# A change to a kernel

A Trainium2 kernel in raw Bass. Each change is traced through the code before it is run; then its result is given, and at the end why.

## The inputs

From the reference program:

~~~python
D_MODEL = 1024
BATCH = 1
SEQ = 256
DEPTH = 2
HEAD_DIM = 64
BLOCK_Q = 128
ROPE_THETA = 10000.0
RMS_EPS = 1e-6
NEG_INF = -1e30
D_FF = 2816
NSA_HEADS = 8
NSA_KV_HEADS = 2
CMP_BLOCK = 32
CMP_STRIDE = 16
CMP_HIDDEN = 256
SLC_BLOCK = 64
N_SELECT = 16
NSA_WINDOW = 512
FORCE_SCORE = 1e9
SWA_HEADS = 8
SWA_KV_HEADS = 2
SWA_WINDOW = 128
FOX_HEADS = 8
MLA_HEADS = 8
MLA_Q_RANK = 256
MLA_KV_RANK = 128
MLA_NOPE_DIM = 64
MLA_ROPE_DIM = 32
MLA_V_DIM = 64
NSA_Q_COLS = NSA_HEADS * HEAD_DIM
NSA_KV_COLS = NSA_KV_HEADS * HEAD_DIM
NSA_GATE_COLS = 3 * NSA_HEADS
SWA_Q_COLS = SWA_HEADS * HEAD_DIM
SWA_KV_COLS = SWA_KV_HEADS * HEAD_DIM
EVEN_SPLITS = (NSA_Q_COLS,) + (NSA_KV_COLS,) * 6 + (NSA_GATE_COLS, SWA_Q_COLS, SWA_KV_COLS, SWA_KV_COLS)
EVEN_IN_COLS = sum(EVEN_SPLITS)
EVEN_OUT_COLS = NSA_Q_COLS + SWA_Q_COLS
FOX_COLS = FOX_HEADS * HEAD_DIM
ODD_SPLITS = (FOX_COLS, FOX_COLS, FOX_COLS, FOX_HEADS, MLA_Q_RANK, MLA_KV_RANK, MLA_ROPE_DIM)
~~~

The reference program's inputs, by name, type and shape:

~~~text
x: float32 [1, 256, 1024]
l0_ffn1_norm: float32 [1024]
l0_ffn1_w_gate: float32 [1024, 2816]
l0_ffn1_w_up: float32 [1024, 2816]
l0_ffn1_w_down: float32 [2816, 1024]
l0_mix_norm: float32 [1024]
l0_w_in: float32 [1024, 2072]
l0_nsa_gate_b: float32 [24]
l0_nsa_q_norm: float32 [64]
l0_nsa_kc_norm: float32 [64]
l0_nsa_ks_norm: float32 [64]
l0_nsa_kw_norm: float32 [64]
l0_cmp_pos_k: float32 [32, 64]
l0_cmp_pos_v: float32 [32, 64]
l0_cmpk_w1: float32 [2048, 256]
l0_cmpk_w2: float32 [256, 64]
l0_cmpv_w1: float32 [2048, 256]
l0_cmpv_w2: float32 [256, 64]
l0_swa_q_norm: float32 [64]
l0_swa_k_norm: float32 [64]
l0_swa_sinks: float32 [8]
l0_w_out: float32 [1024, 1024]
l0_ffn2_norm: float32 [1024]
l0_ffn2_w_gate: float32 [1024, 2816]
l0_ffn2_w_up: float32 [1024, 2816]
l0_ffn2_w_down: float32 [2816, 1024]
l1_ffn1_norm: float32 [1024]
l1_ffn1_w_gate: float32 [1024, 2816]
l1_ffn1_w_up: float32 [1024, 2816]
l1_ffn1_w_down: float32 [2816, 1024]
l1_mix_norm: float32 [1024]
l1_w_in: float32 [1024, 1960]
l1_fox_f_bias: float32 [8]
l1_fox_q_norm: float32 [64]
l1_fox_k_norm: float32 [64]
l1_mla_q_a_norm: float32 [256]
l1_mla_w_q_b: float32 [256, 768]
l1_mla_kv_a_norm: float32 [128]
l1_mla_w_kv_b: float32 [128, 1024]
l1_mla_q_norm: float32 [96]
l1_mla_k_norm: float32 [96]
l1_w_out: float32 [1024, 1024]
l1_ffn2_norm: float32 [1024]
l1_ffn2_w_gate: float32 [1024, 2816]
l1_ffn2_w_up: float32 [1024, 2816]
l1_ffn2_w_down: float32 [2816, 1024]
~~~

## The kernel

This version passes the check below. Parts that the changes do not touch are left out, as marked.

~~~python
from contextlib import ExitStack
import numpy as np
import concourse.bass as bass
from concourse import mybir
F32 = mybir.dt.float32
F32R = mybir.dt.float32r
BF16 = mybir.dt.bfloat16
ALU = mybir.AluOpType
ACT = mybir.ActivationFunctionType
AX = mybir.AxisListType
P = 128
SEQ = 256
NT = SEQ // P
D = 1024
DC = D // P
# ... lines 16 to 18 left out
HD = 64
EPS = 1e-6
BIG = 1e30
NCMP = 15
CMPH = 256
CB, CS = 32, 16
UNIT = 2048
# ... lines 26 to 40 stand in the diff
U_END = 4 * FFN_UNITS + M0_UNITS + M1_UNITS
NORM_FFN = [0, 2, 3, 5]
NORM_M0, NORM_M1 = 1, 4
T_ID, T_TRI, T_CAUSAL, T_BAND = 0, 128, 384, 512
# ... lines 45 to 54 left out
COLS = {}
# ... lines 56 to 60 left out
    _at += _w
COLS_W = _at
# ... lines 63 to 75 stand in the diff
        def sem(name):
            return ctx.enter_context(nc.semaphore(name))
# ... lines 78 to 80 left out
        place = [base]
        def at(name, shape, dt=F32, offset=None):
            size = int(np.prod(shape[1:])) * (2 if dt == BF16 else 4)
            here = place[0] if offset is None else offset
            if offset is None:
                place[0] = here + (size + 31) // 32 * 32
# ... lines 87 to 94 stand in the diff
        h_lo = at("h_lo", [P, DC, SEQ], F32R)
        a_at = place[0]
        a_hi = at("a_hi", [P, 2, 2, SEQ], F32R)
        a_lo = at("a_lo", [P, 2, 2, SEQ], F32R)
        tab = at("tab", [P, T_COLS])
# ... lines 100 to 111 left out
        ident = tab[:, T_ID:T_ID + P]
# ... lines 113 to 117 left out
        place[0] = arena
# ... lines 119 to 133 left out
        place[0] = p_at
# ... lines 135 to 139 left out
        flat = at("flat", [P, 2, CS, 30])
        glog = at("glog", [P, NT * 24])
        gden1 = at("gden1", [P, NT * 24])
        kcv = at("kcv", [NCMP, 256])
# ... lines 144 to 147 left out
        place[0] = flat_at
        hid = at("hid", [P, 2, 2, 30])
# ... lines 150 to 155 stand in the diff
        nat1 = [at(f"nat1_{i}", [P, NT, 256]) for i in range(4)]
        sq1 = at("sq1", [P, NT, 4 * 96])
# ... lines 158 to 160 left out
        place[0] = m_at
# ... lines 162 to 164 left out
        kT = [at(f"kT{i}", [P, 2, SEQ]) for i in range(3)]
        vN = [at(f"vN{i}", [P, NT, 2 * HD]) for i in range(3)]
        rope_q = [at(f"rope_g{i}", [P, NT, P]) for i in range(5)]
        nsink = at("nsink", [P, 8])
        gate = at("gate", [P, NT * 24])
        pcT = at("pcT", [NCMP, 8, SEQ], offset=h_at)
        place[0] = m_at
        qmT = at("qmT", [96, 8, SEQ])
        kmT = at("kmT", [96, 8, SEQ])
# ... lines 174 to 179 stand in the diff
        fl = at("fl", [P, 16])
        lf = at("lf", [P, NT, 8])
        vm = at("vm", [P, NT, 8, HD])
        kr = at("kr", [P, NT, 32])
# ... lines 184 to 186 left out
        oB_hi = at("oB_hi", [P, 4, SEQ], F32R, offset=h_at + 8 * SEQ * 4)
        oB_lo = at("oB_lo", [P, 4, SEQ], F32R, offset=h_at + 12 * SEQ * 4)
        oA_hi = at("oA_hi", [P, 4, SEQ], F32R, offset=a_at)
        oA_lo = at("oA_lo", [P, 4, SEQ], F32R, offset=a_at + 4 * SEQ * 4)
# ... lines 191 to 197 stand in the diff
        x_loaded = [sem(f"x_loaded{t}") for t in range(NT)]
        ident_loaded = sem("ident_loaded")
        par_loaded = sem("par_loaded")
        rows_loaded = sem("rows_loaded")
        raw_loaded = [sem(f"raw_loaded{i}") for i in range(RAW)]
        hi_ready = sem("hi_ready")
        lo_ready = sem("lo_ready")
        unit_done = sem("unit_done")
# ... lines 206 to 224 left out
        nat_ready = sem("nat_ready")
        hsq_done = sem("hsq_done")
        hss_done = sem("hss_done")
        hrs_ready = sem("hrs_ready")
        hn_ready = sem("hn_ready")
        rot2_ready = sem("rot2_ready")
        rot_ready = sem("rot_ready")
# ... lines 232 to 239 stand in the diff
        ksq_done = sem("ksq_done")
        kss_done = sem("kss_done")
# ... lines 242 to 251 left out
        glog_ready = sem("glog_ready")
        gexp_ready = sem("gexp_ready")
# ... lines 254 to 268 left out
        f_abs = sem("f_abs")
        f_ln = sem("f_ln")
        lf_ready = sem("lf_ready")
        dt_done = sem("dt_done")
        dt_ready = sem("dt_ready")
# ... lines 274 to 284 left out
        def row(name):
            c, w = ROWS[name]
            return rows[:, c:c + w]
# ... lines 288 to 311 left out
        def _(sp):
# ... lines 313 to 321 left out
            def ffn(f):
                u0 = U_FFN[f]
                def gate_up(u, us, c0):
                    for n, w in enumerate((gates[f], ups[f])):
                        load(u + n, slot(us + n, UNIT, STEP), w[:, :, bass.ds(c0, STEP)]).then_inc(raw_loaded[(us + n) % RAW], 16)
                gate_up(u0, u0, 0)
                with sp.Fori(0, (NSTEP - 1) // 2) as i:
                    for half in range(2):
                        us = u0 + 2 + 3 * half
                        gate_up(6 * i + us, us, (2 * i + 1 + half) * STEP)
                        load(6 * i + (us + 2), slot(us + 2, UNIT, D), downs[f][:, bass.ds((2 * i + half) * 2, 2), :])\
                            .then_inc(raw_loaded[(us + 2) % RAW], 16)
                u = u0 + FFN_UNITS - 1
                load(u, slot(u, UNIT, D), downs[f][:, 2 * NSTEP - 2:2 * NSTEP, :]).then_inc(raw_loaded[u % RAW], 16)
            def mixer(u0, w_in, spans, others, w_out, order):
# ... lines 337 to 342 left out
                for n, (src, inner) in enumerate(parts):
                    u = u0 + n
                    load(u, slot(u, src.shape[1] * inner, inner), src).then_inc(raw_loaded[u % RAW], 16)
            ffn(0)
            w1k, w1v = (A[n].rearrange("(c p) n -> p c n", p=P) for n in ("l0_cmpk_w1", "l0_cmpv_w1"))
            mixer(U_M0, A["l0_w_in"], M0_COLS,
                  [(3 + 2 * m + n, (w1[:, 8 * n:8 * n + 8, :], CMPH)) for m, w1 in enumerate((w1k, w1v)) for n in range(2)],
                  A["l0_w_out"], range(4))
            ffn(1)
            ffn(2)
            mixer(U_M1, A["l1_w_in"], M1_COLS,
# ... lines 354 to 362 left out
        def _(pool):
            steps = [0]
            def link(ins):
                steps[0] += 1
                ins.then_inc(g_step, 1)
                pool.wait_ge(g_step, steps[0])
# ... lines 369 to 396 left out
            def compressed_keys():
                pool.wait_ge(kcv_ready, 1)
                nc.gpsimd.tensor_tensor(kc2[:, :], kcv[:, 0:P], kcv[:, 0:P], ALU.mult).then_inc(ksq_done, 1)
                pool.wait_ge(kss_done, 1)
                inverse_rms(srs[:, 3, :], ssq2[:, 3, :], ssq[:, 3, :], HD, 2, krs_ready, parts=NCMP)
# ... lines 402 to 430 left out
        def _(act):
            def split(u, us, size=UNIT, i=0):
                s = us % RAW
                act.wait_ge(raw_loaded[s], 32 * i + (16 * ((u - s) // RAW) + 16))
# ... lines 435 to 440 stand in the diff
                elif u0 + n < U_END:
                    split(u0 + n, u0 + n)
            steps = [0]
            def link(ins):
                steps[0] += 1
                ins.then_inc(a_step, 1)
                act.wait_ge(a_step, steps[0])
            def norm(m):
# ... lines 449 to 457 left out
                for c in range(DC):
                    if c % 2 == 0:
                        act.wait_ge(xT_ready, 4 * m + c // 2 + 1)
                    src = ps[:, 6 + c // 2 % 2, (c % 2) * SEQ:(c % 2 + 1) * SEQ]
# ... lines 462 to 528 left out
            def copy_T(job_bank, dst):
                nc.scalar.activation(dst, ps[:, job_bank, :], ACT.Copy).then_inc(hT_ready, 1)
            def mixer0():
# ... lines 532 to 537 left out
                def rows_out(n):
                    u, bank, h, rope, value = M0_CHAINS[n]
                    act.wait_ge(unit_done, u0 + u + 1)
                    src = ps[:, bank, :].rearrange("p (t n) -> p t n", t=NT)
                    if n >= 2:
                        act.wait_ge(rot_ready, n - 1)
                    ins = nc.scalar.activation(nat[n % 2][:, :, 0:h * HD], src[:, :, 0:h * HD], ACT.Copy)
                    if value is not None:
# ... lines 546 to 555 stand in the diff
                rows_out(1)
                t_evac(0)
                t_evac(1)
                w_split(7)
                w_split(8)
                t_evac(2)
                t_evac(3)
# ... lines 563 to 576 stand in the diff
                nc.scalar.activation(kcT[:, :, 0:NCMP], ps[:, 7, 0:32].rearrange("p (g c) -> p g c", g=2)[:, :, 0:NCMP],
                                     ACT.Copy).then_inc(kcT_ready, 1)
# ... lines 579 to 584 left out
                nc.scalar.activation(lc[:, :, :, 0:NCMP].rearrange("p t h c -> p (t h) c"),
                                     lc[:, :, :, 0:NCMP].rearrange("p t h c -> p (t h) c"), ACT.Exp).then_inc(lc_exp, 1)
# ... lines 587 to 593 left out
                for b in range(4):
                    act.wait_ge(pcT_done, b + 1)
                    nc.scalar.activation(pcT[:, 2 * b:2 * b + 2, :].rearrange("p h t -> p (h t)"), ps[0:NCMP, (4, 7)[b % 2], :], ACT.Copy)\
# ... lines 597 to 603 stand in the diff
                o0 = len(M0_TJOBS)
                c0 = len(M0_CHAINS)
                def rows_out(n):
                    what, part, u = M1_CHAINS[n]
                    act.wait_ge(unit_done, u0 + u + 1)
                    if what in ("mq", "mk"):
                        z = natm[part]
                        if what == "mk":
# ... lines 612 to 618 left out
                            src = z[:, :, :]
                        else:
                            src = ps[:, 4 + 2 * part:6 + 2 * part, 0:384]
                            nc.scalar.activation(z[:, :, :], src, ACT.Copy)
                        act.wait_ge(hss_done, c0 + n)
# ... lines 624 to 644 stand in the diff
                    if n == 0:
                        c = COLS["l1_mla_q_a_norm"][0]
                        for k in range(2):
                            ins = nc.scalar.activation(cq_hi[:, k, :], ps[:, 2, k * SEQ:(k + 1) * SEQ], ACT.Copy, scale=cols[:, c + k:c + k + 1])
                    else:
                        c = COLS["l1_mla_kv_a_norm"][0]
                        ins = nc.scalar.activation(ckv_hi, ps[:, 3, 0:SEQ], ACT.Copy, scale=cols[:, c:c + 1])
                    ins.then_inc(chi_ready, 1)
                def m_evac(n):
                    act.wait_ge(mT_done, n + 1)
                    dst = (qmT if n < 2 else kmT)[:, 4 * (n % 2):4 * (n % 2) + 4, :]
                    nc.scalar.activation(dst.rearrange("p (b h) t -> p b (h t)", b=2), ps[0:96, 2:4, :], ACT.Copy).then_inc(mT_ready, 1)
# ... lines 657 to 669 stand in the diff
                w_split(8)
                rows_out(5)
# ... lines 672 to 677 stand in the diff
                rows_out(8)
                w_split(11)
# ... lines 680 to 699 stand in the diff
            norm(0)
            act.dma_start(rows[:, :], A["rows"].partition_broadcast(P)).then_inc(rows_loaded, 16)
            act.dma_start(tab[:, P:T_COLS], A["shape_tables"][:, P:T_COLS]).then_inc(rows_loaded, 16)
# ... lines 703 to 709 left out
            nc.scalar.activation(mask1w[:, 0:P], tab[:, T_BAND:T_BAND + P], ACT.Copy).then_inc(cast_ready, 1)
# ... lines 711 to 722 left out
        def _(dve):
            steps = [0]
            def link(ins):
                steps[0] += 1
                ins.then_inc(v_step, 1)
                dve.wait_ge(v_step, steps[0])
            def split(u, us, size=UNIT):
# ... lines 730 to 735 stand in the diff
                elif u0 + n < U_END:
                    split(u0 + n, u0 + n)
            def norm(m):
                for t in range(NT):
                    dve.wait_ge(rstd_ready, NT * m + t + 1)
                    nc.vector.tensor_scalar(xn[:, t, :], x[:, t, :], rstd[:, m, t:t + 1], None, ALU.mult).then_inc(xn_ready, 1)
                for c in range(DC):
                    dve.wait_ge(hhi_ready, DC * m + 2 * (c // 2) + 2)
                    src = ps[:, 6 + c // 2 % 2, (c % 2) * SEQ:(c % 2 + 1) * SEQ]
                    nc.vector.scalar_tensor_tensor(out=h_lo[:, c, :], in0=src, scalar=gain_col(m, c), in1=h_hi[:, c, :].bitcast(F32),
                                                   op0=ALU.mult, op1=ALU.subtract).then_inc(hlo_ready, 1)
            def add_to_x(m, bank, scale, last_unit):
                for t in range(NT):
                    if t == 0:
                        dve.wait_ge(acc_ready, m + 1)
                    else:
                        dve.wait_ge(unit_done, last_unit + 1)
                    b = bank + 2 * t
                    nc.vector.scalar_tensor_tensor(out=x[:, t, :], in0=ps[:, b:b + 2, :].rearrange("p b n -> p (b n)"), scalar=scale,
                                                   in1=x[:, t, :], op0=ALU.mult, op1=ALU.add).then_inc(x_updated, 1)
# ... lines 756 to 848 left out
            def mixer0():
# ... lines 850 to 903 left out
                def compressed_keys():
                    dve.wait_ge(ksq_done, 1)
                    nc.vector.tensor_reduce(ssq[0:NCMP, 3, 0:2], kc2[:, :].rearrange("p (g d) -> p g d", g=2), AX.X, ALU.add).then_inc(kss_done, 1)
                    dve.wait_ge(krs_ready, 1)
                    kn = kcv[:, 0:P].rearrange("p (g d) -> p g d", g=2)
                    link(nc.vector.tensor_tensor(kn, kn, srs[0:NCMP, 3, 0:2, None].to_broadcast([NCMP, 2, HD]), ALU.mult))
                    c = ROWS["l0_nsa_kc_norm"][0]
                    nc.vector.tensor_tensor(kcd[:, :].rearrange("p (g two d) -> p g two d", g=2, two=2),
                                            kn[:, :, None, :].to_broadcast([NCMP, 2, 2, HD]),
                                            rows[0:NCMP, None, None, c:c + HD].to_broadcast([NCMP, 2, 2, HD]), ALU.mult).then_inc(kcn_ready, 1)
# ... lines 914 to 917 left out
                def compressed_shift():
# ... lines 919 to 923 left out
                    nc.vector.tensor_tensor(lc3, lc3, lc_n[:, :, None].to_broadcast([P, 16, NCMP]), ALU.add).then_inc(lc_shift, 1)
                def compressed_probabilities():
# ... lines 926 to 929 left out
                    link(nc.vector.reciprocal(lc_r[:, :], lc_d[:, :]))
                    g0 = gate[:, :].rearrange("p (t h b) -> p (t h) b", t=NT, b=3)[:, :, 0]
# ... lines 932 to 956 stand in the diff
                chain(3)
# ... lines 958 to 962 left out
                chain(5)
# ... lines 964 to 970 stand in the diff
                u0 = U_M1
                c0 = len(M0_CHAINS)
# ... lines 973 to 981 left out
                def chain_rows(n):
                    what, part, _ = M1_CHAINS[n]
                    return (natm[part] if what in ("mq", "mk") else nat1[{"cq": 3, "ckv": 2, "q": part, "k": 2 + part}[what]])
                def sums(n):
                    what, part, _ = M1_CHAINS[n]
                    dve.wait_ge(hsq_done, c0 + n + 1)
                    if what in ("cq", "ckv"):
                        w = 256 if what == "cq" else P
                        dst, src = ssq[:, n % 4, 0:NT], sq1[:, :, 0:w]
                    else:
                        w = 96 if what in ("mq", "mk") else HD
                        dst, src = ssq[:, n % 4, :].rearrange("p (t h) -> p t h", t=NT), heads4(sq1[:, :, 0:4 * w], 4, w)
# ... lines 994 to 1012 left out
                def rotated(n, m):
                    what, part, _ = M1_CHAINS[n]
                    z = heads4(natm[part][:, :, :], 4, 96)
                    dve.wait_ge(hn_ready, c0 + m + 1)
                    dve.wait_ge(rot2_ready, c0 + m + 1)
                    link(nc.vector.tensor_tensor(z, z, mtab[int(what == "mk")][:, :, None, 0:96].to_broadcast([P, NT, 4, 96]), ALU.mult))
                    nc.vector.tensor_tensor(z[:, :, :, HD:96], z[:, :, :, HD:96], heads4(r2[:, :, :], 4, 32), ALU.add).then_inc(mrot_ready, 1)
                def c_lo(n):
                    dve.wait_ge(chi_ready, n + 1)
                    if n == 0:
                        cc = COLS["l1_mla_q_a_norm"][0]
                        for k in range(2):
                            ins = nc.vector.scalar_tensor_tensor(out=cq_lo[:, k, :], in0=ps[:, 2, k * SEQ:(k + 1) * SEQ], scalar=cols[:, cc + k:cc + k + 1],
                                                                 in1=cq_hi[:, k, :].bitcast(F32), op0=ALU.mult, op1=ALU.subtract)
                    else:
                        cc = COLS["l1_mla_kv_a_norm"][0]
                        ins = nc.vector.scalar_tensor_tensor(out=ckv_lo, in0=ps[:, 3, 0:SEQ], scalar=cols[:, cc:cc + 1],
                                                             in1=ckv_hi.bitcast(F32), op0=ALU.mult, op1=ALU.subtract)
                    ins.then_inc(clo_ready, 1)
# ... lines 1032 to 1047 stand in the diff
                sums(4)
                rotated(3, 0)
# ... lines 1050 to 1063 left out
                scaled(8)
                rotated(8, 3)
# ... lines 1066 to 1086 stand in the diff
            nc.vector.memset(mask1[:, 0:P], 0.0).then_inc(const_ready, 1)
            norm(0)
# ... lines 1089 to 1102 left out
        def _(pe):
            def passes(dst, lhs, rhs, start, stop):
                nc.tensor.matmul(dst, lhs[0], rhs[0], start=start, stop=False)
                nc.tensor.matmul(dst, lhs[0], rhs[1], start=False, stop=False)
                return nc.tensor.matmul(dst, lhs[1], rhs[0], start=False, stop=stop)
            def wslot(us, size, inner):
                return tuple(w[us % SPLIT][:, 0:size].rearrange("p (a b) -> p a b", b=inner) for w in (w_hi, w_lo))
# ... lines 1110 to 1244 left out
            def attention(a0, a1, before_loop=None):
# ... lines 1246 to 1251 left out
                for j in range(j0, j1):
# ... lines 1253 to 1255 left out
                    if j + 3 < j1:
                        att_qk_odd(j + 3)
# ... lines 1258 to 1268 stand in the diff
                ins.then_inc(unit_done, 1)
            def out_proj(u0, first, e0, parts):
                for e in range(4):
                    us = u0 + first + e
                    pe.wait_ge(lo_ready, us + 1)
                    pe.wait_ge(olo_ready, e0 + e + 1)
                    down(us, parts(e), e == 3, 4, start=e == 0).then_inc(unit_done, 1)
            def mixer0():
                u0 = U_M0
                def tjob(j):
                    n, what = M0_TJOBS[j]
# ... lines 1280 to 1282 left out
                    src = t1[n % 2] if what == "rot" and M0_CHAINS[n][2] == 4 else qg
                    for c in range(2):
                        for t in range(NT):
                            ins = nc.tensor.transpose(ps[:, 5 + j % 2, c * SEQ + t * P:c * SEQ + (t + 1) * P],
# ... lines 1287 to 1311 stand in the diff
                w = wslot(u0, UNIT, 256)
                for m in range(2):
                    for k in range(DC):
                        pe.wait_ge(hlo_ready, DC * NORM_M0 + k + 1)
                        ins = passes(ps[:, 4, m * SEQ:(m + 1) * SEQ], tuple(v[:, k, m * P:(m + 1) * P] for v in w),
                                     (h_hi[:, k, :], h_lo[:, k, :]), k == 0, k == DC - 1)
                ins.then_inc(unit_done, 1)
                proj(1)
                proj(2)
                tjob(0)
                tjob(1)
                hidden(3)
                hidden(4)
                tjob(2)
# ... lines 1326 to 1332 stand in the diff
                        for half in range(2):
# ... lines 1334 to 1339 stand in the diff
                    ins = nc.tensor.transpose(ps[:, 7, g * 16:g * 16 + NCMP], kcd[:, g * P:(g + 1) * P], ident[0:NCMP, 0:NCMP])
                ins.then_inc(kcT_done, 1)
# ... lines 1342 to 1367 left out
                def compressed_values():
                    tjob(8)
                    pe.wait_ge(nat_ready, len(M0_CHAINS))
                    pe.wait_ge(pcT_ready, 4)
                    for g in range(2):
                        for par in range(2):
                            nc.tensor.matmul(ps[par * HD:(par + 1) * HD, g, :].rearrange("p (c t) -> p c t", c=2), kcv[:, P + g * HD:P + (g + 1) * HD],
                                             pcT[:, 4 * g + par:4 * g + 4:2, :], start=True, stop=False)
# ... lines 1376 to 1398 stand in the diff
                        for t in range(NT):
                            ins = nc.tensor.transpose(ps[:, 2 + n, c * SEQ + t * P:c * SEQ + (t + 1) * P], nat1[3 - n][:, t, c * P:(c + 1) * P], ident)
                    ins.then_inc(cT_done, 1)
                def m_T(n):
                    pe.wait_ge(mrot_ready, n + 1)
                    if n:
                        pe.wait_ge(mT_ready, n)
                    for h in range(4):
                        for t in range(NT):
                            ins = nc.tensor.transpose(ps[0:96, 2 + h // 2, (h % 2) * SEQ + t * P:(h % 2) * SEQ + (t + 1) * P],
                                                      natm[n % 2][:, t, h * 96:(h + 1) * 96], ident)
# ... lines 1410 to 1417 stand in the diff
                w = wslot(u0 + 3, 1536, 768)
                for half in range(2):
# ... lines 1420 to 1423 left out
                ins.then_inc(unit_done, 1)
                proj(4)
                pe.wait_ge(clo_ready, 2)
                pe.wait_ge(hsq_done, c0 + 5)
                pe.wait_ge(lo_ready, u0 + 6)
                w = wslot(u0 + 5, 1024, 1024)
                for half in range(2):
                    for t in range(NT):
# ... lines 1432 to 1450 stand in the diff
                        for t in range(NT):
                            ins = nc.tensor.transpose(ps[:, FOX_T_BANK[j], c * SEQ + t * P:c * SEQ + (t + 1) * P],
# ... lines 1453 to 1471 stand in the diff
            ffn(0)
# ... lines 1473 to 1492 left out
        for at_, dim in ((T_R64 + tile * P, 64), (T_R32 + tile * 64, 32)):
# ... lines 1494 to 1518 left out
~~~

## The check

Each version is built for the chip and then run in the instruction-level simulator with its race detector on. The run must end, and the outputs must be finite and agree with the reference within bounds. A version can fail by a data race, a semaphore race, a deadlock, NaN or inf, wrong values, a read of memory that it has not written, or a refusal by the build. The simulator fills memory that was never written with NaN and refuses most reads of bytes that still belong to an earlier tile.

## Change 1, to the kernel above

~~~diff
--- before.py
+++ after.py
@@ -26,15 +26,18 @@
 RAW, SPLIT = 3, 6
 LEAD = 4
 FFN_UNITS = 3 * NSTEP
-M0_COLS = [(512, 256), (0, 256), (256, 256), (1280, 24), (768, 256), (1024, 256), (1304, 256), (1560, 256), (1816, 256)]
+M0_COLS = [(512, 256), (0, 256), (256, 256), (1280, 128), (768, 256), (1024, 256), (1304, 256), (1560, 256), (1816, 256)]
 M0_PROJ = [0, 1, 2, 7, 8, 9, 10, 11, 12]
-M1_COLS = [(1544, 256), (1800, 160), (0, 256), (256, 256), (512, 256), (768, 256), (1536, 8), (1024, 256), (1280, 256)]
-M1_PROJ = [0, 1, 2, 4, 6, 7, 8, 9, 10]
-NPROJ = 9
-M0_UNITS = NPROJ + 4 + 4
-M1_UNITS = NPROJ + 2 + 4
-M0_SIZES = {u: DC * w for u, (_, w) in zip(M0_PROJ, M0_COLS)} | {u: UNIT for u in (3, 4, 5, 6, *range(NPROJ + 4, M0_UNITS))}
-M1_SIZES = {u: DC * w for u, (_, w) in zip(M1_PROJ, M1_COLS)} | {3: 2 * 768, 5: 1024} | {u: UNIT for u in range(NPROJ + 2, M1_UNITS)}
+M1_COLS = [(1536, 256), (1704, 256), (0, 256), (256, 256), (512, 256), (768, 256), (1024, 256), (1280, 256)]
+M1_PROJ = [0, 1, 2, 4, 6, 7, 8, 9]
+NPROJ = len(M0_PROJ)
+M0_OUT = NPROJ + 4
+M0_UNITS = M0_OUT + 4
+M1_OUT = len(M1_PROJ) + 2
+M1_UNITS = M1_OUT + 4
+M0_EXACT = (3, 4, 5, 6)
+M0_SIZES = {u: DC * w for u, (_, w) in zip(M0_PROJ, M0_COLS)} | {u: UNIT for u in (3, 4, 5, 6, *range(M0_OUT, M0_UNITS))}
+M1_SIZES = {u: DC * w for u, (_, w) in zip(M1_PROJ, M1_COLS)} | {3: 2 * 768, 5: 1024} | {u: UNIT for u in range(M1_OUT, M1_UNITS)}
 U_FFN = [0, FFN_UNITS + M0_UNITS, 2 * FFN_UNITS + M0_UNITS, 3 * FFN_UNITS + M0_UNITS + M1_UNITS]
 U_M0 = FFN_UNITS
 U_M1 = 3 * FFN_UNITS + M0_UNITS
@@ -63,13 +66,13 @@
 A_M0, A_M1, A_END = 0, 6, 10
 SLC, WIN, SWA, FOX, MLA = range(5)
 ATT = [(SLC, 0), (SLC, 1), (WIN, 0), (WIN, 1), (SWA, 0), (SWA, 1), (MLA, 0), (MLA, 1), (FOX, 0), (FOX, 1)]
-FOX_T_BANK = (6, 7, 0, 3)
+FOX_T_BANK = (6, 7, 1, 3)
 JOBS = 3
 QK_RING, T_RING, PT_RING = 4, 2, 5
 OUT_OF = {2: 0, 3: 1, 4: 2, 5: 3, 6: 4, 7: 5, 8: 6, 9: 7}
 M0_CHAINS = [(1, 0, 4, 0, None), (2, 1, 4, 0, None), (8, 1, 2, 1, 0), (9, 2, 2, 2, 1), (10, 3, 4, 3, None), (11, 0, 4, 3, None), (12, 1, 2, 4, 2)]
 M0_TJOBS = [(0, "rot"), (0, "gain"), (1, "rot"), (1, "gain"), (2, "rot"), (3, "rot"), (4, "rot"), (5, "rot"), (6, "rot")]
-M1_CHAINS = [("cq", 0, 0), ("ckv", 0, 1), ("q", 0, 2), ("mq", 0, 3), ("mq", 1, 3), ("q", 1, 4), ("mk", 0, 5), ("k", 0, 6), ("mk", 1, 5), ("k", 1, 7)]
+M1_CHAINS = [("cq", 0, 1), ("ckv", 0, 1), ("q", 0, 2), ("mq", 0, 3), ("mq", 1, 3), ("q", 1, 4), ("mk", 0, 5), ("k", 0, 6), ("mk", 1, 5), ("k", 1, 7)]
 def trunk(nc, A, out):
     ctx = ExitStack()
     with ctx:
@@ -87,8 +90,10 @@
                 assert place[0] <= top, (name, place[0] - top)
             return nc.alloc_sbuf_tensor_at(name, shape, dt, offset=here)
         raw = [at(f"raw{i}", [P, UNIT]) for i in range(RAW)]
+        w_at = place[0]
         w_hi = [at(f"w_hi{i}", [P, UNIT], F32R) for i in range(SPLIT)]
         w_lo = [at(f"w_lo{i}", [P, UNIT], F32R) for i in range(SPLIT)]
+        w_half0, w_half1 = ([at(f"w_half{h}_{i}", [P, UNIT // 2], offset=w_at + (h * SPLIT + i) * UNIT * 4) for i in range(SPLIT)] for h in range(2))
         x = at("x_res", [P, NT, D])
         h_at = place[0]
         h_hi = at("h_hi", [P, DC, SEQ], F32R)
@@ -150,6 +155,7 @@
         kc2 = at("kc2", [NCMP, P])
         kcd = at("kcd", [NCMP, 256])
         kcT = at("kcT", [P, 2, 16])
+        gateT = at("gateT", [24, SEQ], offset=place[0])
         lc = at("lc", [P, NT, 8, 16])
         assert place[0] <= flat_at + 2 * CS * 30 * 4
         place[0] = p_at
@@ -174,6 +180,7 @@
         vf = at("vf", [P, NT, 512])
         negDT = at("negDT", [8, SEQ])
         dnat = at("dnat", [P, NT, 8])
+        f_raw = at("f_raw", [P, NT, 8])
         fz = at("fz", [P, 16])
         fa = at("fa", [P, 16])
         fe = at("fe", [P, 16])
@@ -191,7 +198,6 @@
         mtab = [at(f"mtab{i}", [P, NT, P], offset=a_at + (4 * i + 3) * SEQ * 4) for i in range(2)]
         a_hi_flat = a_hi[:, :, :, :].rearrange("p a b c -> p (a b c)")
         a_lo_flat = a_lo[:, :, :, :].rearrange("p a b c -> p (a b c)")
-        flat_hi, flat_lo = (v[:, 0:960].rearrange("p (m c b) -> p m c b", m=2, b=30) for v in (a_hi_flat, a_lo_flat))
         cq_hi, cq_lo = (v[:, 0:512].rearrange("p (c t) -> p c t", c=2) for v in (a_hi_flat, a_lo_flat))
         ckv_hi, ckv_lo = (v[:, 512:768] for v in (a_hi_flat, a_lo_flat))
         ps = ctx.enter_context(nc.psum_tensor("ps", [P, 8, 512], F32))
@@ -232,8 +238,8 @@
         hT_done = sem("hT_done")
         hT_ready = sem("hT_ready")
         flat_built = sem("flat_built")
-        flathi_ready = sem("flathi_ready")
-        flatlo_ready = sem("flatlo_ready")
+        gateT_ready = sem("gateT_ready")
+        gate_done = sem("gate_done")
         hid_ready = sem("hid_ready")
         kcv_done = sem("kcv_done")
         kcv_ready = sem("kcv_ready")
@@ -435,6 +441,10 @@
                 if u >= SPLIT:
                     act.wait_ge(unit_done, 6 * i + (u - (SPLIT - 1)))
                 nc.scalar.activation(w_hi[us % SPLIT][:, 0:size], raw[s][:, 0:size], ACT.Copy).then_inc(hi_ready, 1)
+            def copy_half(u):
+                act.wait_ge(raw_loaded[u % RAW], 16 * (u // RAW) + 16)
+                act.wait_ge(unit_done, u - (SPLIT - 1))
+                nc.scalar.activation(w_half0[u % SPLIT][:, :], raw[u % RAW][:, 0:UNIT // 2], ACT.Copy).then_inc(hi_ready, 1)
             def split_list(u0, sizes, n):
                 if n < len(sizes):
                     split(u0 + n, u0 + n, sizes[n])
@@ -546,10 +556,11 @@
                         ins = nc.scalar.activation(vN[value][:, :, :], src[:, :, P:2 * P], ACT.Copy)
                     ins.then_inc(nat_ready, 1)
                 def w_split(n):
-                    split_list(u0, M0_SIZES, n)
+                    if n in M0_EXACT:
+                        copy_half(u0 + n)
+                    else:
+                        split_list(u0, M0_SIZES, n)
                 w_split(4)
-                act.wait_ge(flat_built, 1)
-                nc.scalar.activation(flat_hi, flat[:, :, :, :], ACT.Copy).then_inc(flathi_ready, 1)
                 w_split(5)
                 rows_out(0)
                 w_split(6)
@@ -563,14 +574,15 @@
                 w_split(9)
                 w_split(10)
                 act.wait_ge(unit_done, u0 + 7)
-                act.wait_ge(flatlo_ready, 1)
                 nc.scalar.activation(hid[:, :, :, :].rearrange("p m b n -> p b m n"),
                                      ps[:, 2:4, 0:64].rearrange("p b (m n) -> p b m n", m=2)[:, :, :, 0:30], ACT.Silu).then_inc(hid_ready, 1)
                 w_split(11)
+                act.wait_ge(unit_done, u0 + 8)
+                nc.scalar.activation(gateT[:, :], ps[0:24, 0, 0:SEQ], ACT.Copy).then_inc(gateT_ready, 1)
+                act.wait_ge(kcv_done, 1)
+                nc.scalar.activation(kcv[:, :], ps[0:NCMP, 4, 0:256], ACT.Copy).then_inc(kcv_ready, 1)
                 act.wait_ge(glog_ready, 1)
                 nc.scalar.activation(gden1[:, :], glog[:, :], ACT.Exp, scale=-1.0).then_inc(gexp_ready, 1)
-                act.wait_ge(kcv_done, 1)
-                nc.scalar.activation(kcv[:, :], ps[0:NCMP, 4, 0:256], ACT.Copy).then_inc(kcv_ready, 1)
                 w_split(12)
                 rows_out(2)
                 act.wait_ge(kcT_done, 1)
@@ -597,7 +609,7 @@
                         .then_inc(pcT_ready, 1)
                 t_evac(8)
                 attention(A_M0, A_M1)
-                for n in (17, 18, 19, 20):
+                for n in range(M0_UNITS, M0_UNITS + LEAD):
                     w_split(n)
             def mixer1():
                 u0 = U_M1
@@ -624,21 +636,26 @@
                         nc.scalar.activation(sq1[:, :, :], src, ACT.Square).then_inc(hsq_done, 1)
                         return
                     b = M1_PROJ.index(u) % 2
+                    if what == "cq":
+                        src = ps[:, 1, :].rearrange("p (t n) -> p t n", t=NT)[:, :, 88:96]
+                        nc.scalar.activation(nat1[3][:, :, 248:256], src, ACT.Copy)
+                        nc.scalar.activation(sq1[:, :, 248:256], src, ACT.Square).then_inc(hsq_done, 1)
+                        return
                     w = P if what == "ckv" else 256
+                    at_ = 96 if what == "ckv" else 0
                     src = ps[:, b, :].rearrange("p (t n) -> p t n", t=NT)
                     dst = nat1[{"cq": 3, "ckv": 2, "q": part, "k": 2 + part}[what]]
                     if what == "k":
                         act.wait_ge(cT_done, 2 - part)
-                    nc.scalar.activation(dst[:, :, 0:w], src[:, :, 0:w], ACT.Copy)
+                    nc.scalar.activation(dst[:, :, 0:w], src[:, :, at_:at_ + w], ACT.Copy)
                     if what == "ckv":
-                        nc.scalar.activation(kr[:, :, :], src[:, :, P:160], ACT.Copy)
-                    if n:
-                        act.wait_ge(hss_done, c0 + n)
-                    nc.scalar.activation(sq1[:, :, 0:w], src[:, :, 0:w], ACT.Square).then_inc(hsq_done, 1)
+                        nc.scalar.activation(kr[:, :, :], src[:, :, 224:256], ACT.Copy)
+                    act.wait_ge(hss_done, c0 + n)
+                    nc.scalar.activation(sq1[:, :, 0:w], src[:, :, at_:at_ + w], ACT.Square).then_inc(hsq_done, 1)
                 def values_out(u):
                     act.wait_ge(unit_done, u0 + u + 1)
                     b = M1_PROJ.index(u) % 2
-                    nc.scalar.activation(vf[:, :, (u - 9) * 256:(u - 8) * 256], ps[:, b, :].rearrange("p (t n) -> p t n", t=NT), ACT.Copy)\
+                    nc.scalar.activation(vf[:, :, (u - 8) * 256:(u - 7) * 256], ps[:, b, :].rearrange("p (t n) -> p t n", t=NT), ACT.Copy)\
                         .then_inc(nat_ready, 1)
                 def c_hi(n):
                     act.wait_ge(cT_done, n + 1)
@@ -657,13 +674,18 @@
                 def w_split(n):
                     split_list(u0, M1_SIZES, n)
                 w_split(4)
+                act.wait_ge(unit_done, u0 + 1)
+                src = ps[:, 0, :].rearrange("p (t n) -> p t n", t=NT)
+                nc.scalar.activation(nat1[3][:, :, 0:248], src[:, :, 8:256], ACT.Copy)
+                nc.scalar.activation(f_raw[:, :, :], src[:, :, 0:8], ACT.Copy)
+                nc.scalar.activation(sq1[:, :, 0:248], src[:, :, 8:256], ACT.Square).then_inc(nat_ready, 1)
+                w_split(5)
                 rows_out(0)
-                w_split(5)
                 rows_out(1)
+                w_split(6)
                 c_hi(0)
-                w_split(6)
+                c_hi(1)
                 rows_out(2)
-                c_hi(1)
                 w_split(7)
                 rows_out(3)
                 rows_out(4)
@@ -672,6 +694,9 @@
                 w_split(9)
                 rows_out(6)
                 m_evac(0)
+                act.wait_ge(f_abs, 1)
+                link(nc.scalar.activation(fe[:, :], fa[:, :], ACT.Exp, scale=-1.0))
+                nc.scalar.activation(fl[:, :], fe[:, :], ACT.Ln, bias=1.0).then_inc(f_ln, 1)
                 w_split(10)
                 rows_out(7)
                 m_evac(1)
@@ -680,20 +705,16 @@
                 rows_out(9)
                 m_evac(2)
                 w_split(12)
-                act.wait_ge(f_abs, 1)
-                link(nc.scalar.activation(fe[:, :], fa[:, :], ACT.Exp, scale=-1.0))
-                nc.scalar.activation(fl[:, :], fe[:, :], ACT.Ln, bias=1.0).then_inc(f_ln, 1)
+                values_out(8)
+                m_evac(3)
                 w_split(13)
                 values_out(9)
-                m_evac(3)
-                w_split(14)
-                values_out(10)
                 for j in range(4):
                     act.wait_ge(hT_done, o0 + j + 1)
                     dst = (qfT[:, 0:2, :], qfT[:, 2:4, :], kfT[:, 0:2, :], kfT[:, 2:4, :])[j]
                     copy_T(FOX_T_BANK[j], dst.rearrange("p c t -> p (c t)"))
                 attention(A_M1, A_END)
-                for n in (15, 16, 17, 18):
+                for n in range(M1_UNITS, M1_UNITS + LEAD):
                     w_split(n)
             act.dma_start(ident, A["shape_tables"][:, T_ID:T_ID + P]).then_inc(ident_loaded, 16)
             act.dma_start(par[:, :], A["columns"]).then_inc(par_loaded, 16)
@@ -730,6 +751,9 @@
                 dve.wait_ge(hi_ready, u + 1)
                 nc.vector.tensor_tensor(w_lo[us % SPLIT][:, 0:size], raw[us % RAW][:, 0:size],
                                         w_hi[us % SPLIT][:, 0:size].bitcast(F32), ALU.subtract).then_inc(lo_ready, 1)
+            def copy_half(u):
+                dve.wait_ge(hi_ready, u + 1)
+                nc.vector.tensor_copy(w_half1[u % SPLIT][:, :], raw[u % RAW][:, UNIT // 2:UNIT]).then_inc(lo_ready, 1)
             def split_list(u0, sizes, n):
                 if n < len(sizes):
                     split(u0 + n, u0 + n, sizes[n])
@@ -932,25 +956,26 @@
                     link(nc.vector.tensor_tensor(lc_r[:, :], lc_r[:, :], g0, ALU.mult))
                     nc.vector.tensor_tensor(lc3, lc3, lc_r[:, :, None].to_broadcast([P, 16, NCMP]), ALU.mult).then_inc(pc_ready, 1)
                 def w_split(n):
-                    split_list(u0, M0_SIZES, n)
+                    if n in M0_EXACT:
+                        copy_half(u0 + n)
+                    else:
+                        split_list(u0, M0_SIZES, n)
                 w_split(4)
                 build_flat()
-                dve.wait_ge(flathi_ready, 1)
-                nc.vector.tensor_tensor(flat_lo, flat[:, :, :, :], flat_hi.bitcast(F32), ALU.subtract).then_inc(flatlo_ready, 1)
                 w_split(5)
                 chain(0)
                 w_split(6)
                 chain(1)
                 for n in (7, 8, 9, 10, 11):
                     w_split(n)
-                dve.wait_ge(unit_done, u0 + 8)
+                dve.wait_ge(gate_done, 1)
                 gb = row("l0_nsa_gate_b")[:, None, :].to_broadcast([P, NT, 24])
                 nc.vector.tensor_tensor(glog[:, :].rearrange("p (t c) -> p t c", t=NT),
-                                        ps[:, 0, :].rearrange("p (t n) -> p t n", t=NT)[:, :, 0:24], gb, ALU.add).then_inc(glog_ready, 1)
+                                        ps[:, 0, SEQ:SEQ + 48].rearrange("p (t n) -> p t n", t=NT), gb, ALU.add).then_inc(glog_ready, 1)
+                compressed_keys()
                 dve.wait_ge(gexp_ready, 1)
                 link(nc.vector.tensor_scalar(gden1[:, :], gden1[:, :], 1.0, None, ALU.add))
                 link(nc.vector.reciprocal(gate[:, :], gden1[:, :]))
-                compressed_keys()
                 w_split(12)
                 chain(2)
                 w_split(13)
@@ -964,7 +989,7 @@
                 w_split(16)
                 chain(6)
                 attention(A_M0, A_M1)
-                for n in (17, 18, 19, 20):
+                for n in range(M0_UNITS, M0_UNITS + LEAD):
                     w_split(n)
                 add_to_x(NORM_M0, 4, 1.0, u0 + M0_UNITS - 1)
             def mixer1():
@@ -1032,16 +1057,20 @@
                 def w_split(n):
                     split_list(u0, M1_SIZES, n)
                 w_split(4)
+                w_split(5)
                 sums(0)
-                w_split(5)
                 scaled(0)
                 sums(1)
                 scaled(1)
+                w_split(6)
                 c_lo(0)
-                w_split(6)
+                c_lo(1)
                 sums(2)
-                c_lo(1)
                 scaled(2)
+                dve.wait_ge(nat_ready, c0 + 1)
+                fb = row("l1_fox_f_bias")[:, None, :].to_broadcast([P, NT, 8])
+                link(nc.vector.tensor_tensor(fz[:, :].rearrange("p (t h) -> p t h", t=NT), f_raw[:, :, :], fb, ALU.add))
+                nc.vector.scalar_tensor_tensor(out=fa[:, :], in0=fz[:, :], scalar=-1.0, in1=fz[:, :], op0=ALU.mult, op1=ALU.max).then_inc(f_abs, 1)
                 w_split(7)
                 sums(3)
                 scaled(3)
@@ -1066,21 +1095,15 @@
                 sums(9)
                 w_split(12)
                 scaled(9)
-                dve.wait_ge(unit_done, u0 + 9)
-                fb = row("l1_fox_f_bias")[:, None, :].to_broadcast([P, NT, 8])
-                link(nc.vector.tensor_tensor(fz[:, :].rearrange("p (t h) -> p t h", t=NT),
-                                             ps[:, 0, :].rearrange("p (t n) -> p t n", t=NT)[:, :, 0:8], fb, ALU.add))
-                nc.vector.scalar_tensor_tensor(out=fa[:, :], in0=fz[:, :], scalar=-1.0, in1=fz[:, :], op0=ALU.mult, op1=ALU.max).then_inc(f_abs, 1)
-                w_split(13)
                 dve.wait_ge(f_ln, 1)
                 nc.vector.scalar_tensor_tensor(out=lf[:, :, :].rearrange("p t h -> p (t h)"), in0=fz[:, :], scalar=0.0, in1=fl[:, :],
                                                op0=ALU.min, op1=ALU.subtract).then_inc(lf_ready, 1)
-                w_split(14)
+                w_split(13)
                 dve.wait_ge(dt_done, 1)
-                nc.vector.tensor_scalar(negDT[:, :], ps[0:8, 1, 0:SEQ], -1.0, None, ALU.mult)
-                nc.vector.tensor_copy(dnat[:, :, :].rearrange("p t h -> p (t h)"), ps[:, 1, SEQ:SEQ + 16]).then_inc(dt_ready, 1)
+                nc.vector.tensor_scalar(negDT[:, :], ps[0:8, 0, 0:SEQ], -1.0, None, ALU.mult)
+                nc.vector.tensor_copy(dnat[:, :, :].rearrange("p t h -> p (t h)"), ps[:, 0, SEQ:SEQ + 16]).then_inc(dt_ready, 1)
                 attention(A_M1, A_END)
-                for n in (15, 16, 17, 18):
+                for n in range(M1_UNITS, M1_UNITS + LEAD):
                     w_split(n)
                 add_to_x(NORM_M1, 4, 1.0, u0 + M1_UNITS - 1)
             nc.vector.memset(zero_b[:, :], 0.0)
@@ -1258,11 +1281,13 @@
                     if j > j0:
                         att_pv(j - 1)
                 att_pv(j1 - 1)
-            def project(u0, n, width, bank):
+            def project(u0, n, width, bank, between=None):
                 us = u0 + n
                 pe.wait_ge(lo_ready, us + 1)
                 w = wslot(us, DC * width, width)
                 for t in range(NT):
+                    if t and between:
+                        between()
                     for k in range(DC):
                         ins = passes(ps[:, bank, t * 256:t * 256 + width], tuple(v[:, k, t * P:(t + 1) * P] for v in (h_hi, h_lo)),
                                      tuple(v[:, k, :] for v in w), k == 0, k == DC - 1)
@@ -1287,25 +1312,25 @@
                                                       src[:, t, c * P:(c + 1) * P], ident)
                     ins.then_inc(hT_done, 1)
                 def proj(u):
-                    if u in (7, 8):
-                        pe.wait_ge(nat_ready, u - 6)
+                    if u == 8:
+                        pe.wait_ge(nat_ready, 2)
                     if u == 9:
                         pe.wait_ge(hid_ready, 1)
                     if u == 11:
                         pe.wait_ge(glog_ready, 1)
                     if u == 12:
                         pe.wait_ge(nat_ready, 3)
-                    bank = 0 if u == 7 else [c[1] for c in M0_CHAINS if c[0] == u][0]
+                    bank = [c[1] for c in M0_CHAINS if c[0] == u][0]
                     project(u0, u, M0_COLS[M0_PROJ.index(u)][1], bank)
                 def hidden(u):
                     m, n = divmod(u - 3, 2)
-                    pe.wait_ge(flatlo_ready, 1)
+                    pe.wait_ge(flat_built, 1)
                     pe.wait_ge(lo_ready, u0 + u + 1)
-                    w = wslot(u0 + u, UNIT, CMPH)
+                    w = tuple(v[(u0 + u) % SPLIT][:, :].rearrange("p (c n) -> p c n", n=CMPH) for v in (w_half0, w_half1))
                     for half in range(2):
                         for c in range(8):
-                            ins = passes(ps[:, 2 + half, m * 32:m * 32 + 30], tuple(v[:, c, half * P:(half + 1) * P] for v in w),
-                                         (flat_hi[:, m, 8 * n + c, :], flat_lo[:, m, 8 * n + c, :]), n == 0 and c == 0, n == 1 and c == 7)
+                            ins = nc.tensor.matmul(ps[:, 2 + half, m * 32:m * 32 + 30], w[c // 4][:, c % 4, half * P:(half + 1) * P],
+                                                   flat[:, m, 8 * n + c, :], start=n == 0 and c == 0, stop=n == 1 and c == 7)
                     ins.then_inc(unit_done, 1)
                 pe.wait_ge(cast_ready, 1)
                 pe.wait_ge(lo_ready, u0 + 1)
@@ -1326,7 +1351,12 @@
                 tjob(3)
                 hidden(5)
                 hidden(6)
-                proj(7)
+                pe.wait_ge(nat_ready, 1)
+                pe.wait_ge(lo_ready, u0 + 8)
+                w = wslot(u0 + 7, DC * P, P)
+                for k in range(DC):
+                    ins = passes(ps[:, 0, 0:SEQ], tuple(v[:, k, :] for v in w), (h_hi[:, k, :], h_lo[:, k, :]), k == 0, k == DC - 1)
+                ins.then_inc(unit_done, 1)
                 pe.wait_ge(hid_ready, 1)
                 for m in range(2):
                     for g in range(2):
@@ -1334,6 +1364,10 @@
                             ins = nc.tensor.matmul(ps[0:NCMP, 4, m * P + g * HD:m * P + (g + 1) * HD], hid[:, m, half, g * NCMP:(g + 1) * NCMP],
                                                    w2[:, m, half, :], start=half == 0, stop=half == 1)
                 ins.then_inc(kcv_done, 1)
+                pe.wait_ge(gateT_ready, 1)
+                for t in range(NT):
+                    ins = nc.tensor.transpose(ps[:, 0, SEQ + 24 * t:SEQ + 24 * (t + 1)], gateT[:, t * P:(t + 1) * P], ident[0:24, 0:24])
+                ins.then_inc(gate_done, 1)
                 proj(8)
                 pe.wait_ge(kcn_ready, 1)
                 for g in range(2):
@@ -1376,23 +1410,21 @@
                     pe.wait_ge(hT_ready, len(M0_TJOBS))
                 compressed_values()
                 attention(A_M0, A_M1)
-                out_proj(u0, NPROJ + 4, 0, lambda e: (h_hi[:, 2 * e:2 * e + 2, :], h_lo[:, 2 * e:2 * e + 2, :]))
+                out_proj(u0, M0_OUT, 0, lambda e: (h_hi[:, 2 * e:2 * e + 2, :], h_lo[:, 2 * e:2 * e + 2, :]))
             def mixer1():
                 u0 = U_M1
                 c0 = len(M0_CHAINS)
                 o0 = len(M0_TJOBS)
-                def proj(u):
+                def proj(u, between=None):
                     i = M1_PROJ.index(u)
                     if u == 0:
                         pe.wait_ge(hlo_ready, DC * NORM_M1 + DC)
-                    elif u == 9:
-                        pe.wait_ge(hsq_done, c0 + 10)
-                    elif u == 10:
-                        pe.wait_ge(f_abs, 1)
+                    elif u == 2:
+                        pe.wait_ge(nat_ready, c0 + 1)
                     elif i >= 2:
-                        last = M1_PROJ[i - 2]
-                        pe.wait_ge(hsq_done, c0 + 1 + [c[2] for c in M1_CHAINS].index(last))
-                    project(u0, u, M1_COLS[i][1], i % 2)
+                        last = max(n for n, c in enumerate(M1_CHAINS) if c[2] == M1_PROJ[i - 2])
+                        pe.wait_ge(hsq_done, c0 + last + 1)
+                    project(u0, u, M1_COLS[i][1], i % 2, between)
                 def c_T(n):
                     pe.wait_ge(rot_ready, c0 + n + 1)
                     for c in range(2 - n):
@@ -1410,8 +1442,8 @@
                     ins.then_inc(mT_done, 1)
                 proj(0)
                 proj(1)
+                proj(2)
                 c_T(0)
-                proj(2)
                 c_T(1)
                 pe.wait_ge(clo_ready, 1)
                 pe.wait_ge(lo_ready, u0 + 4)
@@ -1432,19 +1464,14 @@
                         ins = passes(ps[:, 4 + 2 * half + t, :], (ckv_hi[:, t * P:(t + 1) * P], ckv_lo[:, t * P:(t + 1) * P]),
                                      tuple(v[:, 0, half * 512:(half + 1) * 512] for v in w), True, True)
                 ins.then_inc(unit_done, 1)
-                m_T(0)
-                proj(6)
-                m_T(1)
-                proj(7)
-                m_T(2)
-                proj(8)
-                proj(9)
-                m_T(3)
-                proj(10)
+                proj(6, lambda: m_T(0))
+                proj(7, lambda: m_T(1))
+                proj(8, lambda: m_T(2))
+                proj(9, lambda: m_T(3))
                 for j in range(4):
                     pe.wait_ge(rot_ready, c0 + 2 + j + 1)
                     if j == 2:
-                        pe.wait_ge(nat_ready, c0 + 2)
+                        pe.wait_ge(nat_ready, c0 + 3)
                     if j == 3:
                         pe.wait_ge(mT_ready, 4)
                     for c in range(2):
@@ -1453,19 +1480,19 @@
                                                       nat1[j][:, t, c * P:(c + 1) * P], ident)
                     ins.then_inc(hT_done, 1)
                 pe.wait_ge(lf_ready, 1)
-                pe.wait_ge(nat_ready, c0 + 1)
+                pe.wait_ge(nat_ready, c0 + 2)
                 tri, ones = tab[:, T_TRI:T_TRI + P], tab[:, T_TRI + P:T_TRI + 2 * P]
-                nc.tensor.matmul(ps[0:8, 1, 0:SEQ], lf[:, 0, :], tab[:, T_TRI:T_TRI + SEQ], start=True, stop=False)
-                nc.tensor.matmul(ps[0:8, 1, P:SEQ], lf[:, 1, :], tri, start=False, stop=True)
-                nc.tensor.matmul(ps[:, 1, SEQ:SEQ + 8], tri, lf[:, 0, :], start=True, stop=True)
-                nc.tensor.matmul(ps[:, 1, SEQ + 8:SEQ + 16], ones, lf[:, 0, :], start=True, stop=False)
-                nc.tensor.matmul(ps[:, 1, SEQ + 8:SEQ + 16], tri, lf[:, 1, :], start=False, stop=True).then_inc(dt_done, 1)
+                nc.tensor.matmul(ps[0:8, 0, 0:SEQ], lf[:, 0, :], tab[:, T_TRI:T_TRI + SEQ], start=True, stop=False)
+                nc.tensor.matmul(ps[0:8, 0, P:SEQ], lf[:, 1, :], tri, start=False, stop=True)
+                nc.tensor.matmul(ps[:, 0, SEQ:SEQ + 8], tri, lf[:, 0, :], start=True, stop=True)
+                nc.tensor.matmul(ps[:, 0, SEQ + 8:SEQ + 16], ones, lf[:, 0, :], start=True, stop=False)
+                nc.tensor.matmul(ps[:, 0, SEQ + 8:SEQ + 16], tri, lf[:, 1, :], start=False, stop=True).then_inc(dt_done, 1)
                 def banks_free():
                     pe.wait_ge(hT_ready, o0 + 4)
                     pe.wait_ge(dt_ready, 1)
                 pe.wait_ge(mT_ready, 4)
                 attention(A_M1, A_END, banks_free)
-                out_proj(u0, NPROJ + 2, 4, lambda e: tuple(v[:, 2 * (e % 2):2 * (e % 2) + 2, :] for v in ((oA_hi, oA_lo) if e < 2 else (oB_hi, oB_lo))))
+                out_proj(u0, M1_OUT, 4, lambda e: tuple(v[:, 2 * (e % 2):2 * (e % 2) + 2, :] for v in ((oA_hi, oA_lo) if e < 2 else (oB_hi, oB_lo))))
             pe.wait_ge(ident_loaded, 16)
             pe.wait_ge(const_ready, 1)
             norm(0, True)
~~~

### Trace

1. Hunks in order.
- Constants: M0 unit 7 widens from 24 to 128 columns; M1 drops the 8-column unit, giving 8 projections, M1_OUT=10, M1_UNITS=14; `M0_EXACT = (3, 4, 5, 6)`.
- FOX_T_BANK[2] moves from bank 0 to 1; chain "cq" moves to unit 1.
- Buffers: w_half0/w_half1 over w_hi/w_lo, gateT over lc's bytes, new f_raw; flat_hi/lo removed.
- Semaphores: flathi/flatlo removed, gateT_ready/gate_done added.
- ACT: copy_half, a w_split branch in mixer0, gateT copy, kcv copy moved; in mixer1 cq in two pieces, values 8/9, softplus earlier.
- DVE: copy_half, same branch, gate logits from bank 0 columns 256:304, compressed_keys earlier, f bias earlier, dt from bank 0.
- PE: `between` in project, plain fp32 hidden matmuls, transposed gate projection, gate transposes, new waits, dt in bank 0.

2. Unit 7, loading. Column offsets are 512+6*128=1280 and 1280+24=1304, so 1280:1408 lies inside 2072 columns. Size is 8*128=1024. The result `ps[:, 0, 0:SEQ]` has gate logits in rows 0..23, matching `ps[0:24, 0, 0:SEQ]`. Bank 0 held chain 0 (unit 1), and `pe.wait_ge(nat_ready, 1)` guards it.

3. Gate handoff: can it deadlock? ACT runs w_split(11), waits unit_done u0+8, copies gateT, waits kcv_done, copies kcv, then waits glog_ready. PE runs unit 7, kcv, waits gateT_ready, transposes, increments gate_done. DVE waits gate_done after w_split(11), writes glog, then does compressed_keys, which needs kcv_ready through Pool. Each producer precedes its consumer. proj(11), the next bank-0 writer, waits glog_ready.

4. gateT and lc share bytes. hid 480, kc2 512, kcd 1024, kcT 128 precede it, so gateT occupies 2144:3168 of flat's 2*16*30*4=3840 bytes. Flat's last reader is hidden(6), counted in unit_done u0+7; ACT has waited for u0+8. lc's producer lines are partly left out; its logits need kcT, which PE transposes after the gateT transposes, and the Trainium skill says matmuls complete in program order.

5. copy_half, layout. UNIT=2048, so w_half0[i] starts at w_at+i*8192, the bytes of w_hi[i], and w_half1[i] starts at w_at+(6+i)*8192, the bytes of w_lo[i]. The count `16 * (u // RAW) + 16` equals split's `16 * ((u - s) // RAW) + 16` at i=0. DVE waits hi_ready u+1, so the slot is free and raw is loaded. SBUF to SBUF fp32 copies are legal on both engines.

6. Which units actually go through copy_half? STEP=256 (2048/8), NSTEP=11, FFN_UNITS=33, so U_M0=33. The exact units are 36, 37, 38, 39. In mixer0 both ACT and DVE start with `w_split(4)`, then 5, 6, and so on. n=3 is never passed to mixer0's w_split. Yet hidden(3) waits lo_ready u0+4=37, so unit 36 must be prepared earlier.

7. Who prepares unit 36? LEAD=4, and mixer0 ends with `range(M0_UNITS, M0_UNITS + LEAD)` and mixer1 with `range(M1_UNITS, M1_UNITS + LEAD)`, preparing the next phase's first four units. The same lead must come at the end of ffn(0), for units 33..36. That code is in left-out lines, which the diff does not touch. copy_half is a new name, defined in this diff, and its only calls are in mixer0's two w_splits. Thus unit 36 can only have been prepared by the old split, either directly or through split_list: split_list is also unchanged and calls `split(u0 + n, u0 + n, sizes[n])`.

8. Contents at slot 36%6=0. split writes w_hi[0][:,0:2048] as the rounded weight and w_lo[0][:,0:2048] as raw minus rounded. hidden(3) takes `w[c // 4][:, c % 4, ...]`. For c=0..3 it reads w_half0[0], the first 1024 rounded weights: right columns, slightly rounded. For c=4..7 it reads w_half1[0], which is the residual of columns 0:1024. Those should be raw weights 1024:2048; instead they are tiny residuals of other rows.

9. Units 37..39 by contrast: n=4,5,6 go through copy_half, so c=4..7 read raw[:,1024:2048]. Only m=0 (key compression), n=0, chunks 4..7 are lost: 4 of 16 chunks of 128, a quarter of the contraction for the key hidden layer. Everything there is finite, initialised and ordered: lo_ready reaches 37, so no hang or race results.

10. Does it reach the output? Bank 2/3 columns 0:30 go through Silu to hid, w2, kcv, normalisation and kcT, then the compressed probabilities pc, which weight kcv values in the attention output. Nothing cancels the missing terms. With 256 positions there are only four 64-blocks against N_SELECT 16, so selection is not much affected, but the compressed branch is.

11. mixer1 columns. f is 1536:1544, cq 1544:1800, ckv 1800:1928, kr 1928:1960. Unit 0 yields f at 0:8 and cq's 248; unit 1 (from 1704) yields cq's last 8 at 88:96, ckv at 96:224, kr at 224:256. All indices agree. rows_out(1) waits hss_done c0+1 before overwriting sq1.

12. mixer1 banks. Units 0,1,2,4,6,7,8,9 go to banks 0,1,0,1,0,1,0,1. proj(2) waits nat_ready 8 (unit 0 read out). proj(4) waits hsq_done c0+2, after both chains on unit 1. values_out(8) gives nat_ready 9, which guards dt in bank 0; values_out(9) gives 10, which guards FOX transpose j=2 in bank 1. These agree.

13. m_T inside project: it runs between the t=0 and t=1 groups, into banks 2 and 3, while project uses 0 or 1, so no open group is cleared. ACT's m_evac(3) before values_out(9) needs m_T(3), inside proj(9), which needs m_evac(2) and rotated(8,3); both precede. w_split(12) needs unit_done u0+7, w_split(13) u0+8, both reached before. f_abs is set after scaled(2), long before ACT waits on it. f_raw adds 64 bytes; the region's total cannot be formed.

14. Weighing. No race, hang or illegal operand shows in the printed lines. The certain fault is unit 36: prepared as a hi/lo pair, read as two halves. It gives finite but wrong compressed keys on every schedule. The remaining doubt is the left-out tail of ffn and the width of the bound. The forecast is wrong values.

Verdict before the run: it gives wrong values (chance of passing: 13 in 100).

### Result

The version read memory that it had not written, or went out of bounds.

~~~text
RuntimeError: Attempt to read data for sbuf tensor w_half0_0_64 (id: 22) accessed memory that's potentially conflicting with
  - w_hi0_52 (line 91, 
~~~

## Trying a fix

Steps 6 to 8 found it: unit 36 goes through `split`, while `hidden(3)` reads halves. The refused `w_half0_0_64` is slot 36 % 6 = 0 and the owner is `w_hi0_52`; ids 22 and 91 are tensor and line. The message is cut. `split` must dispatch all exact units.

~~~diff
--- before.py
+++ after.py
@@ -437,4 +437,6 @@
         def _(act):
             def split(u, us, size=UNIT, i=0):
+                if us - U_M0 in M0_EXACT:
+                    return copy_half(us)
                 s = us % RAW
                 act.wait_ge(raw_loaded[s], 32 * i + (16 * ((u - s) // RAW) + 16))
@@ -749,4 +751,6 @@
                 dve.wait_ge(v_step, steps[0])
             def split(u, us, size=UNIT):
+                if us - U_M0 in M0_EXACT:
+                    return copy_half(us)
                 dve.wait_ge(hi_ready, u + 1)
                 nc.vector.tensor_tensor(w_lo[us % SPLIT][:, 0:size], raw[us % RAW][:, 0:size],
~~~

Both engines now turn unit 36 into raw halves whichever caller reaches `split`, so `hidden(3)` reads the tensors last written there. The waits and increments stay those of `split`. The remaining risk is a left-out ffn tail that passes a different `us` or bypasses `split`, and a fault that this early refusal hid in mixer0 or mixer1. No space is added. Chance of passing: 77 in 100.

The patched version read memory that it had not written, or went out of bounds.

~~~text
RuntimeError: Attempt to read data for sbuf tensor w_half0_0_64 (id: 22) accessed memory that's potentially conflicting with
  - w_hi0_52 (line 91, 
~~~

### A second try, on top of the first

The first try fell short: its dispatch did not take effect for unit 36, and the same message stands. Tensor `w_half0_0_64`, id 22, is read while `w_hi0_52`, line 91, still owns bytes; the rest is cut. Of units 36 to 39 only 36 % 6 gives slot 0. Units 37, 38 and 39 enter `copy_half` through `w_split(4)`, `w_split(5)` and `w_split(6)`. Unit 36 comes from the left-out tail of ffn, likely with a `us` other than 36 on the Activation engine, so a test on `us` cannot be relied on. Change 1 set the fault off in `hidden(3)`. The repair lets `hidden(3)` read what the old path writes, `w_hi` plus `w_lo`, against plain `flat`. The dispatch is removed, since one engine alone taking it would leave a mixed pair.

~~~diff
--- before.py
+++ after.py
@@ -437,6 +437,4 @@
         def _(act):
             def split(u, us, size=UNIT, i=0):
-                if us - U_M0 in M0_EXACT:
-                    return copy_half(us)
                 s = us % RAW
                 act.wait_ge(raw_loaded[s], 32 * i + (16 * ((u - s) // RAW) + 16))
@@ -751,6 +749,4 @@
                 dve.wait_ge(v_step, steps[0])
             def split(u, us, size=UNIT):
-                if us - U_M0 in M0_EXACT:
-                    return copy_half(us)
                 dve.wait_ge(hi_ready, u + 1)
                 nc.vector.tensor_tensor(w_lo[us % SPLIT][:, 0:size], raw[us % RAW][:, 0:size],
@@ -1332,8 +1328,11 @@
                     pe.wait_ge(lo_ready, u0 + u + 1)
                     w = tuple(v[(u0 + u) % SPLIT][:, :].rearrange("p (c n) -> p c n", n=CMPH) for v in (w_half0, w_half1))
+                    pair = tuple(v[(u0 + u) % SPLIT][:, 0:UNIT].bitcast(F32).rearrange("p (c n) -> p c n", n=CMPH) for v in (w_hi, w_lo))
                     for half in range(2):
                         for c in range(8):
-                            ins = nc.tensor.matmul(ps[:, 2 + half, m * 32:m * 32 + 30], w[c // 4][:, c % 4, half * P:(half + 1) * P],
-                                                   flat[:, m, 8 * n + c, :], start=n == 0 and c == 0, stop=n == 1 and c == 7)
+                            views = [v[:, c, :] for v in pair] if u < LEAD else [w[c // 4][:, c % 4, :]]
+                            for k, v in enumerate(views):
+                                ins = nc.tensor.matmul(ps[:, 2 + half, m * 32:m * 32 + 30], v[:, half * P:(half + 1) * P],
+                                                       flat[:, m, 8 * n + c, :], start=n == 0 and c == 0 and k == 0, stop=n == 1 and c == 7)
                     ins.then_inc(unit_done, 1)
                 pe.wait_ge(cast_ready, 1)
~~~

For unit 36 both products, rounded weight and residual times `flat`, accumulate in the same PSUM columns, and only the very first matmul starts the group. `lo_ready` 37 covers both tensors, and no count or space changes. The kernel before the change read this same pair here. The risks left are the F32 view of a rounded tensor as a matmul operand and a second fault in later lines that the refusal hid. Chance of passing: 82 in 100.

The patched version passed the check.

The run confirms that `hidden(3)` can use the pair in slot 0; no chip ran it. It cures the fault and gives up the exact copy for unit 36, with two products per chunk. Preparing the halves where the left-out lines of `ffn` prepare unit 36 should also mend it; that was not run. The first try's "whichever caller reaches `split`" was refuted: its run gave the same refusal. That unit 36 is prepared in a tail of `ffn`, that both engines pass `us` 36, and later that `us` differs on Activation, were guesses at left-out lines.

## Why change 1 failed

The deciding rule is in the stated check: most reads of bytes that still belong to an earlier tile are refused, and this matmul operand's read is one of them. A slot that a matmul reads as its weights has to be read through the tensor that last wrote it; a bitcast of that tensor, as in the second try, is still that tensor. In the kernel before the change every unit was split and `hidden` read through `wslot`, so writer and reader agreed whichever phase prepared the unit.

A chip would be harmed too: by the code, `w_half1[0]` holds residuals of columns 0:1024 in place of raw columns 1024:2048. The size of the output error was not run.

The trace in hindsight. Steps 6 to 8 reached the right unit, slot and writer. The class was lost in step 9, "Everything there is finite, initialised and ordered", and again in step 14. The bytes are initialised, but the step assumed that this is all the simulator asks. `w_half0` is a separate `at(...)` tensor laid over `w_hi` by `offset=w_at + ...`. Step 5 had set out that overlap and step 7 had named `split` as the last writer. Asking under which name the slot was written would have given the refused read, met in `hidden(3)` before any output is compared. The effect traced in steps 8 to 10 follows for the chip, but the simulator stops before it.

The first try repeated a risk of step 7: that step took the tail's writer from the unchanged `split`, but its arguments stand in left-out lines. The patched version needed no knowledge of them, because it changed the reader.

The gateT bytes 2144:3168, the mixer1 column ranges and the bank sequence hold on recount.

To carry over. When a unit's storage format changes, list which units an earlier phase prepares ahead and by which function. Where the new format is an aliased tensor, most readers whose slot was written under the other name, a matmul's operands among them, are refused by the simulator before any value is compared.
